# A change to a kernel

A Trainium2 kernel in Tile. Each change is traced through the code before it is run; then its result is given, and at the end why.

## The inputs

From the reference program:

~~~python
D_MODEL = 1024
BATCH = 1
SEQ = 1024
DEPTH = 1
D_SSM = 512
SSM_GROUP = 16
N_SSM_GROUPS = D_SSM // SSM_GROUP
SSM_STATE = 64
D_ATTN = D_MODEL - D_SSM
HEAD_DIM = 64
N_Q_HEADS = D_ATTN // HEAD_DIM
N_KV_HEADS = 2
Q_PER_KV = N_Q_HEADS // N_KV_HEADS
KV_DIM = N_KV_HEADS * HEAD_DIM
D_IN = D_SSM + D_ATTN + 2 * KV_DIM
WINDOW = 128
BLOCK = 128
N_BUCKETS = 32
MAX_DISTANCE = 128
D_FF = 2816
CONV_WIDTH = 3
N_MOD = 6
EPS = 1e-6
NEG_INF = -1e30
kernel_name = "hymba_s5_swa_sink_convffn_adaln"
~~~

The reference program's inputs, by name, type and shape:

~~~text
x: float32 [1, 1024, 1024]
c: float32 [1, 1024]
w_mod: float32 [1, 1024, 6144]
b_mod: float32 [1, 6144]
norm1_w: float32 [1, 1024]
w_in: float32 [1, 1024, 1280]
lam_re: float32 [1, 32, 64]
lam_im: float32 [1, 32, 64]
log_dt: float32 [1, 32]
ssm_b_re: float32 [1, 32, 64, 16]
ssm_b_im: float32 [1, 32, 64, 16]
ssm_c_re: float32 [1, 32, 16, 64]
ssm_c_im: float32 [1, 32, 16, 64]
ssm_d: float32 [1, 512]
w_glu: float32 [1, 512, 512]
b_glu: float32 [1, 512]
q_norm_w: float32 [1, 64]
k_norm_w: float32 [1, 64]
rel_bias: float32 [32, 8]
sinks: float32 [1, 8]
out_norm_ssm: float32 [1, 512]
out_norm_attn: float32 [1, 512]
w_out: float32 [1, 1024, 1024]
norm2_w: float32 [1, 1024]
w_up: float32 [1, 1024, 5632]
conv_w: float32 [1, 3, 5632]
conv_b: float32 [1, 5632]
w_down: float32 [1, 2816, 1024]
~~~

## The kernel

This version passes the check below. Parts that the changes do not touch are left out, as marked.

~~~python
import itertools
import math
from contextlib import ExitStack, contextmanager
import concourse.bass as bass
import concourse.tile as tile
from concourse import mybir
from concourse._compat import with_exitstack
F32 = mybir.dt.float32
F32R = mybir.dt.float32r
I32 = mybir.dt.int32
AF = mybir.ActivationFunctionType
ALU = mybir.AluOpType
ADD, SUB, MUL, MAX, MIN = ALU.add, ALU.subtract, ALU.mult, ALU.max, ALU.min
L = 1024
D = 1024
NG, NP, NH = 32, 64, 16
T = 8
NC_ = L // T
DH = 64
FFT = 22
VW = 383
SMALL = {}
# ... lines 23 to 30 left out
NSMALL = _off
PICK = {
# ... lines 33 to 35 left out
MOD_AT = (12, 14, 15, 13, 10, 12, 14, 12, 14, 10, 13, 15, 15, 15, 15, 12)
def pick(name, i):
    return PICK[name][i % len(PICK[name])]
# ... lines 39 to 41 left out
MAGIC = 12582912.0
# ... lines 43 to 47 left out
PI_LO = 3.1415925
@with_exitstack
def hymba_kernel(ctx, tc, xT, c, wmod, wu, wkvq, small, consts, relb, pq, wglu, wout, wup, wdn, out):
    nc = tc.nc
    pool = ctx.enter_context(tc.tile_pool(name="sb", bufs=1))
    pp = ctx.enter_context(tc.tile_pool(name="ps", bufs=1, space=bass.MemoryType.PSUM))
    dp = ctx.enter_context(tc.tile_pool(name="dr", bufs=1, space=bass.MemoryType.DRAM))
    bank = [pp.tile([128, 512], F32, name=f"bk{i}") for i in range(8)]
    SIZES = {"HA": 2048, "HB": 2048, "S16": 4128, "XQ": 4096}
    def new(tag, dt=F32):
        return pool.tile([128, SIZES.get(tag, 1024)], dt, tag=tag, name="t" + tag)
    class RT:
        def __init__(self, ap):
            self.r = ap
            self.f = ap.bitcast(F32)
        def __getitem__(self, key):
            return RT(self.r[key])
    def newr(tag):
        return RT(new(tag, F32R))
    vec, act, pol, sync = nc.vector, nc.scalar, nc.gpsimd, nc.sync
    class PE:
        def __init__(self):
            self.pinned, self.last = False, None
        def issue(self, f, a, k):
            if not self.pinned:
                return f(*a, **k)
            with (tc.issue_after(self.last) if self.last is not None else ExitStack()):
                i = f(*a, **k)
            self.last = i.ins
            return i
        def matmul(self, *a, **k):
            return self.issue(nc.tensor.matmul, a, k)
        def transpose(self, *a, **k):
            return self.issue(nc.tensor.transpose, a, k)
        @contextmanager
        def pin(self, on):
            was, self.pinned = self.pinned, on
            yield
            self.pinned = was
    pe = PE()
    def tt(eng, o, a, b, op):
        return eng.tensor_tensor(out=o, in0=a, in1=b, op=op)
    def ts(o, a, s1, op0, s2=None, op1=None):
        if s2 is None:
            vec.tensor_scalar(out=o, in0=a, scalar1=s1, scalar2=None, op0=op0)
        else:
            vec.tensor_scalar(out=o, in0=a, scalar1=s1, scalar2=s2, op0=op0, op1=op1)
    def stt(o, a, s, b, op0, op1):
        return vec.scalar_tensor_tensor(out=o, in0=a, scalar=s, in1=b, op0=op0, op1=op1)
    ENG = {"v": vec, "p": pol, "a": act}
    def cpy(e, o, i):
        if e == "a":
            act.copy(o, i)
        else:
            ENG[e].tensor_copy(out=o, in_=i)
    def split(x, src, hi_eng="a", lo_eng="v"):
        hi, lo = x
        cpy(hi_eng, hi.r, src)
        tt(ENG[lo_eng], lo.r, src, hi.f, SUB)
    def mm3(o, a, b, start, stop, chain=False):
        pe.matmul(o, a[0].r, b[0].r, start=start, stop=False, skip_group_check=chain)
        pe.matmul(o, a[0].r, b[1].r, start=False, stop=False, skip_group_check=chain)
        pe.matmul(o, a[1].r, b[0].r, start=False, stop=stop, skip_group_check=chain)
    def sl(x, cols):
        return x[0][:, cols], x[1][:, cols]
    def gh(ap):
        return ap.rearrange("p (g h) -> p g h", h=16)
    def half(t):
        return t[:, 0:512], t[:, 512:1024]
    sm = pool.tile([128, NSMALL], F32, name="sm")
    sync.dma_start(out=sm, in_=small)
    def S(name, j=0, n=None):
        o, w = SMALL[name]
        return sm[:, o + j:o + (w if n is None else j + n)]
    cn = pool.tile([128, 384], F32, name="cn")
    ident, ones, bdiag = cn[:, 0:128], cn[:, 128:256], cn[:, 256:384]
    early = new("S16")
    cact = new("X7")
    sync.dma_start(out=cact, in_=c.partition_broadcast(128))
    act.activation(out=cact, in_=cact, func=AF.Silu)
    cad = dp.tile([1024], F32, name="cad")
    sync.dma_start(out=cad, in_=cact[0:1, :])
    mod = pool.tile([128, 48], F32, name="mod")
    mods = pool.tile([128, 16], F32, name="mods")
    def emit_mod(j, st, ca):
        sync.dma_start(out=st, in_=wmod[j])
        vec.tensor_tensor_reduce(
            out=st, in0=st, in1=ca, scale=1.0, scalar=S("b_mod", j, 1), op0=MUL, op1=ADD,
            accum_out=mod[:, j:j + 1],
        )
    eps = S("eps")
    def rsqrt_mean(o, t_, ps, n):
        act.activation(out=o, in_=ps, func=AF.Abs_reciprocal_sqrt, scale=1.0 / n, bias=eps)
        act.activation(out=t_, in_=o, func=AF.Square, scale=math.sqrt(0.5 / n))
        stt(t_, ps, n * 1e-6, t_, ADD, MUL)
        stt(o, t_, -1.5, o, ADD, MUL)
    ab, na = [0], [3]
    def abank():
        ab[0] = (ab[0] + 1) % na[0]
        return bank[4 + ab[0]]
    sb_ = [0]
    def sbank():
        sb_[0] = (sb_[0] + 1) % 3
        return bank[5 + sb_[0]]
    mb = [0]
    def mbank():
        mb[0] = (mb[0] + 1) % 4
        return bank[mb[0]]
    evc = {}
    def evac(o, i, key):
        evc[key] = evc.get(key, -1) + 1
        cpy(pick("E" + key, evc[key]), o, i)
    def xtiles():
        xq = new("XQ")
        return [xq[:, k * 1024:(k + 1) * 1024] for k in range(4)] + [new(f"X{k}") for k in range(4, 8)]
    Bu = pool.tile([128, 32], F32, name="Bu")
    n1s = pool.tile([128, 8], F32, name="n1s")
    ts(n1s, S("n1w"), -1.0, MUL)
    hT, wus = [], []
    for k in range(8):
        if k < 2:
            t_ = newr(("HA", "HB")[k])
            hT.append((t_[:, 0:1024], t_[:, 1024:2048]))
        else:
            hT.append((newr(f"H{2 * k}"), newr(f"H{2 * k + 1}")))
    wux = newr("XQ")
    jt = new("A12")[:, 0:512]
    xs = [new("X4"), new("X5"), new("X6"), early[:, 3072:4096]]
    wst = None
    for k in range(8):
        xk = xs[k % 4]
        sync.dma_start(out=xk, in_=xT[k])
        emit_mod(8 + k, early[:, (k % 3) * 1024:(k % 3 + 1) * 1024], cact)
        if k % 2 == 0:
            wst = new(("W0", "A10")[k // 2 % 2])
            sync.dma_start(out=wst, in_=wu[k // 2])
        w = half(newr(f"U{k}") if k < 4 else wux[:, (k - 4) * 1024:(k - 3) * 1024])
        wus.append(w)
        split(w, wst[:, (k % 2) * 512:(k % 2) * 512 + 512])
        stt(mods[:, k:k + 1], mod[:, 8 + k:9 + k], 1.0, n1s[:, k:k + 1], ADD, MUL)
        hi, lo = hT[k]
        act.activation(out=hi.r, in_=xk, func=AF.Identity, scale=mods[:, k:k + 1])
        stt(lo.r, xk, mods[:, k:k + 1], hi.f, MUL, SUB)
        sq = new(("A11", "A1")[k % 2])
        act.activation(out=sq, in_=xk, func=AF.Square)
        if k == 0:
            sync.dma_start(out=cn, in_=consts[:, 0:384])
        for h in range(2):
            pe.matmul(bank[6 + h], ones, sq[:, h * 512:h * 512 + 512], start=(k == 0), stop=(k == 7))
        if k == 1:
            Q12, P12, Bs_t = new("W1"), new("U5"), new("U4")
            sync.dma_start(out=Q12, in_=pq[0])
            sync.dma_start(out=P12, in_=pq[1])
        for j in range(6):
            mm3(bank[j], sl(hT[k], slice(j, 1024, T)), w, k == 0, k == 7)
    rstd = new("X6")
    rc = pool.tile([128, 8], F32, name="rc")
    rtmp = new("A11")
    for h in range(2):
        hs = slice(h * 512, h * 512 + 512)
        rsqrt_mean(rstd[:, hs], rtmp[:, hs], bank[6 + h], D)
    for j in range(T):
        pe.matmul(bank[7][:, j:j + 1], rstd[0:1, j:1024:T], ones[0:1, 0:1], start=True, stop=True)
    act.copy(rc, bank[7][:, 0:8])
    U = new("S16")[:, 0:4096]
    Uv = U.rearrange("p (g d h) -> p g d h", d=8, h=16)
    def u_out(j, b):
        if pick("EU", j) == "a":
            act.activation(out=Uv[:, :, 7 - j, :], in_=gh(b), func=AF.Identity, scale=rc[:, j:j + 1])
        else:
            ts(Uv[:, :, 7 - j, :], gh(b), rc[:, j:j + 1], MUL)
    for j in range(6):
        u_out(j, bank[j])
    for j, b in ((6, bank[6]), (7, bank[0])):
        for k in range(8):
            mm3(b, sl(hT[k], slice(j, 1024, T)), wus[k], k == 0, k == 7)
        u_out(j, b)
    mst = [new("X4"), new("X5"), new("A9")]
    for k in range(8):
        emit_mod(k, mst[k % 3], cact)
    shs = pool.tile([128, 16], F32R, name="shs")
    shr = RT(shs.rearrange("p (k s) -> p k s", s=2))
    act.copy(shr.r[:, :, 0], mod[:, 0:8])
    tt(vec, shr.r[:, :, 1], mod[:, 0:8], shr.f[:, :, 0], SUB)
    def shift_u():
        b = mbank()
        for k in range(8):
            s_ = [shs[:, 2 * k + i:2 * k + i + 1].to_broadcast([128, 128]) for i in range(2)]
            pe.matmul(b, s_[0], wus[k][0].r, start=(k == 0), stop=False)
            pe.matmul(b, s_[0], wus[k][1].r, start=False, stop=False)
            pe.matmul(b, s_[1], wus[k][0].r, start=False, stop=(k == 7))
        tmp = new("A11")[:, 0:512]
        tt(vec, gh(tmp), gh(b), S("mod16").rearrange("p (o h) -> p o h", o=1).to_broadcast([128, 32, 16]), MUL)
        vec.tensor_reduce(out=Bu, in_=gh(tmp), axis=mybir.AxisListType.X, op=ADD)
    Q1, Q2 = Q12[:, 0:512], Q12[:, 512:1024]
    P1, P2 = P12[:, 0:512], P12[:, 512:1024]
    Bbt = pool.tile([128, 528], F32, name="Bbt")
    vec.memset(Bbt[:, 512:528], 0.0)
    Bb, Bsw, s5 = Bbt[:, 0:512], Bs_t[:, 0:512], Bs_t[:, 512:1024]
    V = [s5[:, i * 32:(i + 1) * 32] for i in range(12)]
    pwt = s5[:, 384:512]
    PWr = pool.tile([128, 288], F32, name="PWr").rearrange("p (g d) -> p g d", d=9)
    PWi = pool.tile([128, 288], F32, name="PWi").rearrange("p (g d) -> p g d", d=9)
    def dexp(o, x_, n_, r, p):
        ts(n_, x_, 1.0 / LN2, MUL, MAGIC, ADD)
        ts(n_, n_, -MAGIC, ADD)
        stt(r, n_, -LN2_HI, x_, MUL, ADD)
        stt(r, n_, -LN2_LO, r, MUL, ADD)
        ts(p, r, 1.0 / 5040.0, MUL)
        for q in (720.0, 120.0, 24.0, 6.0, 2.0, 1.0):
            stt(p, p, 1.0 / q, r, ADD, MUL)
        ts(n_, n_, 127.0, MIN, -127.0, MAX)
        ts(n_, n_, 127.0, ADD, 8388608.0, MUL)
        vec.tensor_copy(out=r.bitcast(I32), in_=n_)
        stt(o, p, 1.0, r, ADD, MUL)
    lr, dt, mag, th, sn, cs = V[0:6]
    ts(lr, S("lam_re"), -1e-4, MIN)
    li = S("lam_im")
    dexp(dt, S("log_dt"), V[6], V[7], V[8])
    tt(vec, V[9], dt, lr, MUL)
    dexp(mag, V[9], V[6], V[7], V[8])
    tt(vec, th, dt, li, MUL)
    def trig(o, quarter):
        n_, r = V[6], V[7]
        if quarter:
            ts(n_, th, 1.0 / (2 * math.pi), MUL, 0.25, ADD)
            ts(n_, n_, MAGIC, ADD)
        else:
            ts(n_, th, 1.0 / (2 * math.pi), MUL, MAGIC, ADD)
        ts(n_, n_, -MAGIC, ADD)
        stt(r, n_, -TP1, th, MUL, ADD)
        if quarter:
            ts(r, r, HP1, ADD)
        stt(r, n_, -TP2, r, MUL, ADD)
        if quarter:
            ts(r, r, HP2, ADD)
        stt(r, n_, -TP3, r, MUL, ADD)
        ts(r, r, PI_LO, MIN, -PI_LO, MAX)
        act.activation(out=o, in_=r, func=AF.Sin)
# ... lines 287 to 297 left out
    vec.reciprocal(out=den, in_=den)
    ts(am1, ar, -1.0, ADD)
    tt(vec, t0, am1, lr, MUL)
    tt(vec, t1, ai, li, MUL)
    tt(vec, fr, t0, t1, ADD)
    tt(vec, fr, fr, den, MUL)
    tt(vec, t0, ai, lr, MUL)
    tt(vec, t1, am1, li, MUL)
    tt(vec, fi, t0, t1, SUB)
    tt(vec, fi, fi, den, MUL)
    def cpow(dst, n, src, by):
        o = pwt[:, 0:32 * n].rearrange("p (g d) -> p g d", d=n)
        xr, xi = PWr[:, :, src:src + n], PWi[:, :, src:src + n]
        yr = PWr[:, :, by:by + 1].to_broadcast([128, 32, n])
        yi = PWi[:, :, by:by + 1].to_broadcast([128, 32, n])
        dr, di = PWr[:, :, dst:dst + n], PWi[:, :, dst:dst + n]
        tt(vec, dr, xr, yr, MUL)
        tt(vec, o, xi, yi, MUL)
        tt(vec, dr, dr, o, SUB)
        tt(vec, di, xr, yi, MUL)
        tt(vec, o, xi, yr, MUL)
        tt(vec, di, di, o, ADD)
    cpow(2, 1, 1, 1)
    cpow(3, 2, 1, 2)
    cpow(5, 4, 1, 4)
    def bg(v):
        return v.rearrange("p (g o) -> p g o", o=1).to_broadcast([128, 32, 16])
    f2, t2 = V[0], V[1]
    ts(t0, fi, S("nsgn"), MUL)
    ts(f2, fr, S("nsgn"), MUL)
    ts(t2, fi, -1.0, MUL)
    tt(vec, gh(Bb), gh(Q1), bg(fr), MUL)
    tt(vec, gh(jt), gh(Q2), bg(t0), MUL)
    tt(vec, Bb, Bb, jt, ADD)
    tt(vec, gh(Bsw), gh(Q2), bg(f2), MUL)
    tt(vec, gh(jt), gh(Q1), bg(t2), MUL)
    tt(vec, Bsw, Bsw, jt, ADD)
    act.activation(out=P1, in_=P1, func=AF.Identity, scale=S("sgn"))
    act.activation(out=P2, in_=P2, func=AF.Identity, scale=S("neg"))
    def outer(eng, o, tmp, g0, ng, nd, u, v):
        o = o.rearrange("p (g d h) -> p g d h", d=nd, h=16)
        tmp = tmp.rearrange("p (g d h) -> p g d h", d=nd, h=16)
        shp = [128, ng, nd, 16]
        def bx(w_):
            return gh(w_)[:, g0:g0 + ng, :].rearrange("p g (o h) -> p g o h", o=1).to_broadcast(shp)
        def by(w_):
            return w_[:, g0:g0 + ng, 0:nd].rearrange("p g (d o) -> p g d o", o=1).to_broadcast(shp)
        tt(eng, o, bx(u), by(PWr), MUL)
        tt(eng, tmp, bx(v), by(PWi), MUL)
        tt(eng, o, o, tmp, ADD)
    IB = [new(f"A{5 + i}") for i in range(4)]
    hp = ctx.enter_context(ExitStack())
    hp.enter_context(tc.high_priority(0))
    for i in range(4):
        tmp = new("A10") if i == 3 else IB[i + 1]
        outer(vec, IB[i], tmp, 8 * i, 8, 8, Bb, Bsw)
    hp.close()
    CAt = [new(f"A{i}") for i in range(5)]
    for i in range(4):
        outer(vec, CAt[i][:, 0:1008], CAt[i + 1][:, 0:1008], 7 * i, 7, 9, P1, P2)
    for q in range(2):
        outer(vec, CAt[4][:, q * 288:(q + 1) * 288], CAt[4][:, 600:888], 28 + 2 * q, 2, 9, P1, P2)
    def CA(g):
        return CAt[g // 7][:, (g % 7) * 144:(g % 7 + 1) * 144]
    sA, sB = new("X4"), new("X5")
    scr = [(sA[:, 0:512], sB[:, 0:512]), (sA[:, 512:1024], sB[:, 512:1024])]
    kq = pool.tile([128, 1], F32, name="kq")
    stt(kq, S("qw"), 0.125, S("kw"), MUL, MUL)
    kk = newr("XQ")
    KH, KL = [kk[:, 0:1024], kk[:, 1024:2048]], [kk[:, 2048:3072], kk[:, 3072:4096]]
    vtok = new("A11")
    qx = new("X7")
    qn = []
    bcol = pool.tile([128, 6], F32, name="bcol")
    brow = pool.tile([2, 128 * 2], F32, name="brow")
    def head_w(t):
        wst = new("W0")
        sync.dma_start(out=wst, in_=wkvq[t])
        w = (newr(f"U{2 * (t % 2)}"), newr(f"U{2 * (t % 2) + 1}"))
        split(w, wst)
        if t >= 2:
            qn.append(new(("W1", "U4", "U5")[t - 2]) if t < 5 else qx)
        b, b2, r = abank(), abank(), brow[:, (t % 2) * 128:(t % 2 + 1) * 128]
        for k in range(8):
            ks = slice(k * 128, k * 128 + 128)
            pe.matmul(b[0:2, 0:128], shs[:, 2 * k:2 * k + 2], w[0].r[:, ks], start=(k == 0), stop=False)
            pe.matmul(b[0:2, 0:128], shs[:, 2 * k:2 * k + 2], w[1].r[:, ks], start=False, stop=(k == 7))
        vec.tensor_copy(out=r, in_=b[0:2, 0:128])
        with pe.pin(False):
            pe.matmul(b2[:, 0:1], r, ones[0:2, 0:1], start=True, stop=True)
        vec.tensor_copy(out=bcol[:, t:t + 1], in_=b2[:, 0:1])
        return w
    def head_mm(b, w, k, hs):
        mm3(b, sl(w, slice(k * 128, k * 128 + 128)), sl(hT[k], hs), k == 0, k == 7)
    def head_out(t, h, b):
        hs = slice(h * 512, h * 512 + 512)
        dst = (qx if t < 2 else qn[t - 2])[:, hs]
        bc = bcol[:, t:t + 1]
        tt(vec, dst, b, rstd[:, hs], MUL)
        if t == 1:
            act.activation(out=dst, in_=dst, func=AF.Identity, bias=bc)
            b2 = abank()
            for q in range(4):
                pe.transpose(b2[:, q * 128:(q + 1) * 128], dst[:, q * 128:(q + 1) * 128], ident)
            evac(vtok[:, hs], b2, "V")
            return
        sq, rs = scr[h]
        act.activation(out=sq, in_=dst, func=AF.Square, bias=bc)
        b2 = abank()
        pe.matmul(b2, bdiag, sq, start=True, stop=True)
        rsqrt_mean(rs, sq, b2, DH)
        stt(dst, dst, bc, rs, ADD, MUL)
        if t == 0:
            ts(dst, dst, kq, MUL)
            for kv in range(2):
                p0, p1 = slice(kv * 64, kv * 64 + 64), slice(64 - kv * 64, 128 - kv * 64)
                kh, kl = KH[kv][:, hs], KL[kv][:, hs]
                act.copy(kh.r[p0, :], dst[p0, :])
                act.copy(kh.r[p1, :], dst[p0, :])
                tt(vec, kl.r[p0, :], dst[p0, :], kh.f[p0, :], SUB)
                vec.tensor_copy(out=kl.r[p1, :], in_=kl.f[p0, :])
    halves = [slice(0, 512), slice(512, 1024)]
    def head(t):
        w = head_w(t)
        yield
        for h in range(2):
            b = mbank()
            for k in range(8):
                head_mm(b, w, k, halves[h])
                if k == 7:
                    with pe.pin(False):
                        head_out(t, h, b)
                yield
    pst = ExitStack()
    pst.enter_context(pe.pin(True))
    shift_u()
    h0 = itertools.chain(*[head(t) for t in range(4)])
    next(h0)
    WJt = [new(f"A{9 + i}") for i in range(4)]
    def emit_wj(i):
        b = abank()
        for q in range(4):
            g = 4 * i + q
            pe.transpose(b[:, q * 128:(q + 1) * 128], IB[g // 8][:, (g % 8) * 128:(g % 8 + 1) * 128], ident)
        evac(WJt[i // 2][:, (i % 2) * 512:(i % 2 + 1) * 512], b, "W")
    UTt = [None] * 4
    def emit_ut(i):
        if i % 2 == 0:
            UTt[i // 2] = new(f"A{5 + i // 2}")
        b = abank()
        for q in range(4):
            g = 4 * i + q
            pe.transpose(b[:, q * 128:(q + 1) * 128], U[:, g * 128:(g + 1) * 128], ident)
        for q in range(4):
            g = 4 * i + q
            act.activation(out=UTt[i // 2][:, (g % 8) * 128:(g % 8 + 1) * 128], in_=b[:, q * 128:(q + 1) * 128], func=AF.Identity, bias=Bu[:, g:g + 1])
    for i0, n_ in ((0, 4), (4, 2), (6, 2)):
        for i in range(i0, i0 + n_):
            emit_wj(i)
        for i in range(i0, i0 + n_):
            emit_ut(i)
    def UT(g):
        return UTt[g // 8][:, (g % 8) * 128:(g % 8 + 1) * 128]
    def WJ(g):
        return WJt[g // 8][:, (g % 8) * 128:(g % 8 + 1) * 128]
    scan = new("S16")
    SR = scan[:, 0:2064].rearrange("p (g c) -> p g c", c=129)
    SI = scan[:, 2064:4128].rearrange("p (g c) -> p g c", c=129)
    for i in range(4):
        br_, bi_ = abank(), abank()
        for q in range(4):
            for par in range(2):
                g = 2 * (4 * i + q) + par
                ps = slice(par * 64, par * 64 + 64)
                pe.matmul(br_[ps, q * 128:(q + 1) * 128], WJ(g)[:, 0:64], UT(g), start=True, stop=True)
                pe.matmul(bi_[ps, q * 128:(q + 1) * 128], WJ(g)[:, 64:128], UT(g), start=True, stop=True)
        next(h0)
        evac(SR[:, 4 * i:4 * i + 4, 1:129], br_.rearrange("p (g c) -> p g c", c=128), "I")
        if i != 1:
            next(h0)
        evac(SI[:, 4 * i:4 * i + 4, 1:129], bi_.rearrange("p (g c) -> p g c", c=128), "I")
    vec.memset(SR[:, :, 0:1], 0.0)
    vec.memset(SI[:, :, 0:1], 0.0)
    pst.close()
    em, mid = new("A9"), new("A10")
    rb = em[0:32, 128:136]
    mask = em[:, 256:384]
    vd = dp.tile([8, 128 * VW], F32, name="vd")
    vdv = vd.rearrange("h (p v) -> p h v", v=VW)
    sync.dma_start(out=em[0:32, 0:128], in_=consts[0:32, 384:512])
    sync.dma_start(out=rb, in_=relb)
    pol.memset(mask, -1e30)
    kd = dp.tile([16, 32, 240], F32, name="kd")
    kz = em[0:16, 512:624]
    pol.memset(kz, 0.0)
    sync.dma_start(out=kd[:, :, 0:112], in_=kz.rearrange("p (o x) -> p o x", o=1).to_broadcast([16, 32, 112]))
    rbk = [abank(), abank()]
    for h in range(8):
        pe.matmul(rbk[h // 4][:, (h % 4) * 128:(h % 4 + 1) * 128], rb[:, h:h + 1].to_broadcast([32, 128]),
                  em[0:32, 0:128], start=True, stop=True)
    for j in range(2):
        act.copy(mid[:, j * 512:(j + 1) * 512], rbk[j])
    mk = mask.rearrange("p (o v) -> p o v", o=1)
    sync.dma_start(out=vdv[:, :, 0:128], in_=mk.to_broadcast([128, 8, 128]))
    sync.dma_start(out=vdv[:, :, 256:VW], in_=mk[:, :, 0:127].to_broadcast([128, 8, 127]))
    sync.dma_start(out=vdv[:, :, 128:256], in_=mid.rearrange("p (h v) -> p h v", h=8))
    ka = new("A12")
    kav = ka.rearrange("p (i d h) -> p i d h", d=8, h=16)
    for i2 in range(2):
        b = abank()
        for i1 in range(4):
            for q in range(4):
                g = 8 * q + 4 * i2 + i1
                pe.matmul(b[32 * q:32 * q + 32, i1 * 128:(i1 + 1) * 128], Bbt[:, g * 16:g * 16 + 32], CA(g)[:, 0:128],
                          start=True, stop=True, tile_position=(0, 32 * q))
        evac(ka[:, i2 * 512:(i2 + 1) * 512], b, "K")
    ddv = pool.tile([128, 128], F32, name="ddt").rearrange("p (i h) -> p i h", h=16)
    tt(vec, ddv, S("dskip").rearrange("p (i o) -> p i o", o=1).to_broadcast([128, 8, 16]),
       S("eye16").rearrange("p (o h) -> p o h", o=1).to_broadcast([128, 8, 16]), MUL)
    tt(vec, kav[:, :, 0, :], kav[:, :, 0, :], ddv, ADD)
    for q in range(4):
        sync.dma_start(out=kd[:, 8 * q:8 * q + 8, 112:240],
                       in_=ka[32 * q:32 * q + 16, :].rearrange("p (g x) -> p g x", x=128))
    Tb = [new("A9").rearrange("p (h j) -> p h j", h=4), new("A10").rearrange("p (h j) -> p h j", h=4)]
    for kv in range(2):
        flat = vd[4 * kv:4 * kv + 4, 127:127 + 128 * (VW - 1)]
        sync.dma_start(out=Tb[kv], in_=flat.rearrange("h (p v) -> p h v", v=VW - 1)[:, :, 0:256])
    with pe.pin(True):
        for _ in range(17):
            next(h0, None)
    for _ in h0:
        pass
    last = [(t, w, h, mbank()) for t, w in [(t, head_w(t)) for t in (4, 5)] for h in range(2)]
# ... lines 531 to 535 left out
    ep = pool.tile([128, 14 * 16], F32, name="ep")
# ... lines 537 to 541 left out
        vec.tensor_copy(out=er[0][ps, :], in_=PWr[ps, par:32:2, 8])
        vec.tensor_copy(out=ei[0][ps, :], in_=PWi[ps, par:32:2, 8])
# ... lines 544 to 549 left out
    def cmac(l, dst, src, n):
        step = max(1, 512 // n)
        for g0 in range(0, 16, step):
            g1 = min(16, g0 + step)
            shp = [128, g1 - g0, n]
            tp = bank[7][:, 0:(g1 - g0) * n].rearrange("p (g c) -> p g c", c=n)
            e_r = er[l][:, g0:g1].rearrange("p (g o) -> p g o", o=1).to_broadcast(shp)
            e_i = ei[l][:, g0:g1].rearrange("p (g o) -> p g o", o=1).to_broadcast(shp)
# ... lines 558 to 570 left out
    QS = {}
# ... lines 572 to 586 left out
    def WI(g):
        return WIt[g // 16][:, (g % 16) * 128:(g % 16 + 1) * 128]
# ... lines 589 to 592 left out
        vec.tensor_copy(out=a_[64:128], in_=b_[0:64])
# ... lines 594 to 596 left out
    for i in range(8):
        b = bank[int(pick("YB", i))]
        for q in range(4):
            g = 4 * i + q
            o = b[:, q * 128:(q + 1) * 128]
            st = (SI if g % 2 else SR)[:, g // 2, 0:128]
            pe.matmul(o, UT(g), WI(g), start=True, stop=False)
            pe.matmul(o, st, CA(g)[:, 16:144], start=False, stop=True)
        zo = zc[i // 2].rearrange("p (t g h) -> p g t h", t=8, h=16)[:, 4 * (i % 2):4 * (i % 2) + 4]
        yb = b.rearrange("p (g t h) -> p g t h", t=8, h=16)
        gelus.append(act.activation(out=zo, in_=yb, func=AF.Gelu_apprx_tanh).ins)
    zTt = new("S16")
    zT = [zTt[:, m * 1024:(m + 1) * 1024] for m in range(4)]
    for m in range(4):
        zv = zT[m].rearrange("p (c t) -> p t c", t=8)
        for q2 in range(2):
            b = sbank()
            for q in range(4):
                t_ = 4 * q2 + q
                pe.transpose(b[:, q * 128:(q + 1) * 128], zc[m][:, t_ * 128:t_ * 128 + 128], ident)
            evac(zv[:, 4 * q2:4 * q2 + 4, :], b.rearrange("p (t c) -> p t c", t=4), "Z")
    cact2 = new("X4")
    sync.dma_start(out=cact2, in_=cad.partition_broadcast(128))
    for j in range(16, 24):
        emit_mod(j, new(f"X{5 + j % 3}"), cact2)
    zs = {}
    for h in range(2):
# ... lines 624 to 635 left out
    bw = pool.tile([128, 8], F32, name="bw")
# ... lines 637 to 640 left out
    bg2 = pool.tile([128, 4], F32, name="bg2")
    ts(bg2, S("b_glu"), 0.5, MUL)
    for h in range(2):
        hs = slice(h * 512, h * 512 + 512)
        for n in range(4):
            b = sbank()
# ... lines 647 to 649 left out
            act.activation(out=sg, in_=b, func=AF.Tanh, scale=0.5, bias=bg2[:, n:n + 1])
            stt(zT[n][:, hs], sg, 1.0, zT[n][:, hs], ADD, MUL)
        acc, sq = half(new("A8"))
        for n in range(4):
            src = zT[n][:, hs]
            act.activation(out=(sq if n else acc), in_=src, func=AF.Square)
            if n:
                tt(vec, acc, acc, sq, ADD)
        b = sbank()
        pe.matmul(b, ones, acc, start=True, stop=True)
        rsqrt_mean(rss, sq, b, 2048)
        for n in range(4):
            src = zT[n][:, hs]
            stt(src, src, bw[:, n:n + 1], rss, MUL, MUL)
            mx[n, h] = half(newr(f"A{n + 4 * h}"))
            split(mx[n, h], src)
    def branch_norm(h):
# ... lines 667 to 670 left out
        for m in range(1, 4):
            act.activation(out=sq, in_=src[m], func=AF.Square)
            tt(vec, acc, acc, sq, ADD)
        b = bank[(7, 0)[h]]
        pe.matmul(b, ones, acc, start=True, stop=True)
        rsqrt_mean(rs, yt, b, 512)
        for m in range(4):
            yo = (yt, sq)[m % 2]
            stt(yo, src[m], bw[:, 4 + m:5 + m], rs, MUL, MUL)
            mx[4 + m, h] = half(newr(f"H{8 + 4 * h + m}"))
            split(mx[4 + m, h], yo)
    hp = ctx.enter_context(ExitStack())
    hp.enter_context(tc.high_priority(0))
    yT = [[new(f"U{2 * h + j}").rearrange("p (i t) -> p i t", i=2) for j in range(2)] for h in range(2)]
    att = pool.tile([128, 16 * 20], F32, name="att")
    for n in range(8):
        av = bank[2]
        for kv in range(2):
            u = 2 * n + kv
            w_ = 256 if n else 128
            k0 = (n - 1) * 128 if n else 0
            P = new(("H4", "H5", "A12")[u % 3])[:, 0:4 * w_].rearrange("p (i j) -> p i j", i=4)
            PT = new(("H6", "H7")[u % 2])
            m_, ng, su, es, rd = [att[:, 20 * u + 4 * z:20 * u + 4 * z + 4] for z in range(5)]
            for i2 in range(2):
                b = bank[i2]
                for i1 in range(2):
                    o = b[:, i1 * 256:i1 * 256 + w_]
# ... lines 699 to 708 left out
            tt(vec, es, S("sink", 4 * kv, 4), m_, SUB)
            with tc.issue_after(gelus[7]):
                act.activation(out=es, in_=es, func=AF.Exp)
                for i in range(4):
                    act.activation(out=P[:, i, :], in_=P[:, i, :], func=AF.Exp, bias=ng[:, i:i + 1],
                                   accum_out=su[:, i:i + 1])
            tt(vec, rd, su, es, ADD)
            unit.append(vec.reciprocal(out=rd, in_=rd).ins)
            tt(ENG[pick("PM", u)], P, P, rd.rearrange("p (i o) -> p i o", o=1).to_broadcast([128, 4, w_]), MUL)
            nb = w_ // 128
            for kb in range(nb):
                b = bank[3 + kb]
                for i in range(4):
                    pe.transpose(b[:, i * 128:(i + 1) * 128], P[:, i, kb * 128:kb * 128 + 128], ident)
# ... lines 723 to 730 left out
        if n % 4 == 3:
            branch_norm(n // 4)
    hp.close()
    xq = new("XQ")
    x = [xq[:, k * 1024:(k + 1) * 1024] for k in range(4)] + [new(f"X{k}") for k in range(4, 8)]
    ld = [0]
    slots = [("U0", "U1"), ("U4", "U5"), ("U0", "U1")]
    slots += [(("U4", "U5"), ("U2", "U3"), ("U0", "U1"))[i % 3] for i in range(5)]
    def wload(src):
        i = ld[0]
        ld[0] += 1
        st = new("W0" if i < 4 else f"W{i % 2}")
        sync.dma_start(out=(st if len(src.shape) == 2 else st.rearrange("p (d c) -> p d c", d=2)), in_=src)
        w = (newr(slots[i][0]), newr(slots[i][1]))
        split(w, st)
        return w
    n2s = pool.tile([128, 8], F32, name="n2s")
    ts(n2s, S("n2w"), -1.0, MUL)
    wo2 = wout.rearrange("d p (b c) -> b p d c", b=2)
    def proj(d, h, br_i, b, w):
        for k in range(4):
            mm3(b, sl(w, slice((d % 2) * 512 + k * 128, (d % 2) * 512 + k * 128 + 128)), mx[4 * br_i + k, h], k == 0, k == 3)
        hs = slice(h * 512, h * 512 + 512)
        g1 = mod[:, 16 + d:17 + d]
        if br_i == 0:
            i = act.activation(out=x[d][:, hs], in_=b, func=AF.Identity, scale=g1)
            pol.dma_start(out=x[d][:, hs], in_=xT[d][:, hs], accum_op=ADD)
            return i
        return stt(x[d][:, hs], b, g1, x[d][:, hs], MUL, ADD)
    ma = new("S16")
    cact3 = ma[:, 0:1024]
    sync.dma_start(out=cact3, in_=cad.partition_broadcast(128))
    mst = [ma[:, 1024 * i:1024 * i + 1024] for i in (1, 2, 3)]
    order = (4, 5, 6, 7, 0, 1, 2, 3)
    wS = {}
    for i, d in enumerate(order):
        if i % 2 == 0:
            st = new("W0")
            sync.dma_start(out=st.rearrange("p (d c) -> p d c", d=2), in_=wo2[0, :, d:d + 2])
            t_ = newr(("HA", "HB")[(i // 2 + 1) % 2])
            w = (t_[:, 0:1024], t_[:, 1024:2048])
            split(w, st)
        wS[d] = w
        for h in range(2 if d > 3 else 1):
            proj(d, h, 0, bank[5 + h], w)
        for q in (2 * i, 2 * i + 1):
            with tc.issue_after(unit[MOD_AT[q]]):
                emit_mod(24 + q, mst[q % 3], cact3)
    for k in range(8):
        stt(mods[:, 8 + k:9 + k], mod[:, 32 + k:33 + k], 1.0, n2s[:, k:k + 1], ADD, MUL)
    ht, A = {}, {}
    def spots(*tags):
        out_ = []
        for tag in tags:
            t_ = newr(tag)
            out_ += [half(t_[:, i:i + 1024]) for i in range(0, min(4096, SIZES.get(tag, 1024)), 1024)]
        return out_
    def normed(k, h, rs):
        t_ = ht[k, h]
        stt(t_, x[k][:, h * 512:h * 512 + 512], mods[:, 8 + k:9 + k], rs, MUL, MUL)
        act.activation(out=t_, in_=t_, func=AF.Identity, bias=mod[:, 24 + k:25 + k])
    def operand(i, k, v):
        split(A[i][k], v, "a", "v")
# ... lines 794 to 797 left out
    def raw(f, which):
        i = ri[0]
        ri[0] += 1
        t_ = new(raws[i] if i < LEADS else (("X4", "W0"), ("X5", "W1"))[which][f % 2])
        sync.dma_start(out=t_, in_=wup[f + FFT * which])
        wraw[f, which] = half(t_)
    def weight(f, i):
        i_ = wi_[0]
# ... lines 806 to 826 left out
    M = {}
    CHAIN = {6: 1, 7: 1, 4: 1, 3: 5}
    def product(f, i):
        M[f, i] = M[f, CHAIN[i]] if i in CHAIN else free.pop(0)
        b = bank[M[f, i]]
        for k in range(4):
            mm3(b, sl(wp[f, i], slice(k * 128, k * 128 + 128)), A[i][k], k == 0 and i not in CHAIN, k == 3, i in CHAIN)
    xd = [dp.tile([128, 1024], F32, name=f"xd{d}") for d in range(8)]
    gd = [dp.tile([128, 1024], F32, name=f"gd{f}") for f in range(FFT)]
    accs = {}
    def attn_out(d, h):
        hs = slice(h * 512, h * 512 + 512)
        if d == 0:
            accs[h] = half(new(("H6", "A4")[h]))
        acc, sq = accs[h]
        if d % 2 == 0:
            accs["w"] = wload(wo2[1, :, d:d + 2])
        done = proj(d, h, 1, sbank() if h == 0 else mbank(), accs["w"])
        sync.dma_start(out=xd[d][:, hs], in_=x[d][:, hs])
        if d == 0:
            act.activation(out=acc, in_=x[d][:, hs], func=AF.Square)
        else:
            sq = ((sq,) + tuple(spare[h]))[d % 3]
            act.activation(out=sq, in_=x[d][:, hs], func=AF.Square)
            tt(vec, acc, acc, sq, ADD)
        return done.ins
    def rms(h):
        acc, sq = accs[h]
        pe.matmul(bank[4], ones, acc, start=True, stop=True)
        rsqrt_mean(sq, acc, bank[4], D)
        tags = ("H4", "H5", "H6", "H7") if h else ("A0", "A1", "A2", "A3")
        for k, t_ in enumerate([q for tag in tags for q in half(new(tag))]):
            ht[k, h] = t_
        return sq
    lead, LEADS = 2, 4
    pst = ExitStack()
    pst.enter_context(pe.pin(True))
    spare = {0: half(new("H7"))}
    for d in range(8):
        with tc.issue_after(unit[15]):
            attn_out(d, 0)
    for d in range(lead):
        proj(d, 1, 0, sbank(), wS[d])
    rs = rms(0)
    A[1], A[2] = spots("S16"), spots("A9", "A10", "A11", "A12")
    jobs = [lambda k=k: (normed(k, 0, rs), operand(1 + k // 4, k % 4, ht[k, 0])) for k in range(8)]
    jobs += [lambda f=f: (weight(f, 1), weight(f, 2)) for f in range(LEADS)]
    for d in range(lead, 12):
        if d == 4:
            spare[1] = half(new("A7"))
        after = attn_out(d - 4, 1) if d > 3 else proj(d, 1, 0, sbank(), wS[d]).ins
        with tc.issue_after(after):
            if jobs:
                jobs.pop(0)()
# ... lines 881 to 883 left out
    def took(f, i):
        b = bank[M[f, i]]
        if i == 1:
            uv[f] = new("H6" if f % 2 else "A8")
# ... lines 888 to 894 left out
        elif i == 7:
            ug[f] = new("H7")
            c21, c22 = half(ug[f])
            act.copy(c21, b)
            tt(vec, c22, c21, bank[M[f, 5]], ADD)
        elif i == 4:
            act.copy(half(ug[f])[0], b)
# ... lines 902 to 915 left out
    A[5], A[3], A[6] = spots("HA", "HB"), spots("H8", "H9", "H10", "H11"), spots("H12", "H13", "H14", "H15")
# ... lines 917 to 927 left out
    weight(0, 6)
    A[7] = spots("A4", "A5", "A6", "A7")
    for k in range(4):
        operand(7, k, ht[k, 1])
    weight(0, 7)
    for k in range(4):
        tt(vec, ht[k + 4, 1], ht[k + 4, 0], ht[k + 4, 1], SUB)
    A[4] = spots("A0", "A1", "A2", "A3")
    for k in range(4):
        operand(4, k, ht[k + 4, 1])
    weight(0, 4)
    weight(0, 3)
    cw = S("conv_w")
    def conv(t_, tl, src):
        act.activation(out=t_, in_=src, func=AF.Identity, scale=cw[:, 88 + tl:89 + tl], bias=S("conv_b", tl, 1))
        for lag in (1, 2):
            o = 44 * (2 - lag) + tl
            stt(t_[:, lag:1024], src[:, 0:1024 - lag], cw[:, o:o + 1], t_[:, lag:1024], MUL, ADD)
    g2m = mod[:, 40:48]
    homes = [("H4", "H5", "X4", "X5"), ("S16",), ("A9", "A10", "A11", "A12"), ("HA", "HB"),
             ("H12", "H13", "H14", "H15"), ("A4", "A5", "A6", "A7"), ("A0", "A1", "A2", "A3"),
             ("H8", "H9", "H10", "H11"), ("S16",), ("A9", "A10", "A11", "A12"), ("H4", "H5", "X4", "X5")]
    cn_ = {"slot": 0, "split": 0}
    DEST = {1: (0, 0), 2: (0, 0), 3: (1, 0), 6: (1, 0), 5: (1, 1), 7: (1, 1), 4: (0, 1)}
    G, W = {}, {}
    def fetch(p):
        ts_ = [t_[:, i:i + 1024] for tag in homes[p] for t_ in (new(tag),) for i in range(0, min(4096, SIZES.get(tag, 1024)), 1024)]
        for j in range(2):
            sync.dma_start(out=ts_[j], in_=gd[2 * p + j])
            sync.dma_start(out=ts_[2 + j], in_=wdn[2 * p + j])
            for h in range(2):
                G[p, h, j] = ts_[j][:, h * 512:h * 512 + 512]
                W[p, j, h] = ts_[2 + j][:, h * 512:h * 512 + 512]
    def mixed(v):
        r_ = half(newr(SLOTS[cn_["slot"] % len(SLOTS)]))
        cn_["slot"] += 1
        split(r_, v, "a", "vvp"[cn_["split"] % 3])
        cn_["split"] += 1
        return r_
    SLOTS = ("U0", "U1", "U4", "U5", "U2", "U3", "A8", "H7", "H6")
# ... lines 968 to 989 left out
    def mix_next():
        if len(ready) < len(steps):
            c_, i, p = steps[len(ready)]
            ready.append(operands(i, p))
    def put(i, banks, ds, last):
        h, dd = DEST[i]
        for d in ds:
# ... lines 997 to 999 left out
            if (k, h) in touched:
                stt(o, bank[banks[d]], sc, o, MUL, ADD)
            else:
                act.activation(out=o, in_=bank[banks[d]], func=AF.Identity, scale=sc)
                touched.add((k, h))
            if last and i in (2, 3, 7, 4):
# ... lines 1006 to 1012 left out
    AHEAD = 7
    for n_, (f, i) in enumerate(seq):
        if (f, i) not in M:
            product(f, i)
        took(f, i)
        while todo and seq.index(todo[0]) <= n_ + AHEAD and n_ >= 3:
            weight(*todo.pop(0))
        if i == 5 and f == 1:
            pst.close()
        if i == 4:
            tg = new("X7")
            conv(tg, FFT + f, ug[f])
            act.activation(out=tg, in_=tg, func=AF.Silu)
        elif i == 3:
# ... lines 1027 to 1033 left out
            elif 4 <= f < 12:
                with tc.issue_after(kept.ins):
                    emit_mod(36 + f, new("H5"), cact4)
        if f == FFT - 2 and i == 3:
            fetch(0)
# ... lines 1039 to 1043 left out
    xq = new("XQ")
    xo = [xq[:, k * 1024:(k + 1) * 1024] for k in range(4)] + [new(t_) for t_ in ("W0", "W1", "X6", "X7")]
    fetch_at = {5: 3, 8: 4, 12: 5, 16: 6, 24: 7, 28: 8, 33: 9, 46: 10}
    XL = {21: (0, 1, 2, 3), 30: (4, 5, 6, 7)}
    XP = {24: 0, 25: 1, 26: 2, 27: 3, 33: 4, 34: 5, 35: 6, 36: 7}
    xt, pend, touched, banks = {}, None, set(), {}
    np_ = 0
    AH = 3
    for s_, (c_, i, p) in enumerate(steps):
# ... lines 1053 to 1055 left out
        if s_ in fetch_at:
            with tc.issue_after(kept.ins):
                fetch(fetch_at[s_])
        if s_ in XL:
            for k in XL[s_]:
                xt[k] = new(("H4", "H5", "X4", "X5")[k % 4])
                sync.dma_start(out=xt[k], in_=xd[k])
        if s_ in XP:
# ... lines 1064 to 1071 left out
        if not end:
            for d in range(4):
                mm3(bank[now[d]], sl(ready[s_][0], slice(d * 128, d * 128 + 128)), ready[s_][1],
                    p == ps_[0] and new_, p == ps_[-1], not new_)
        elif p == ps_[-1]:
            for d in range(4):
                for j, q_ in enumerate(ps_):
                    w_, g_ = ready[s_ - len(ps_) + 1 + j]
                    mm3(bank[now[d]], sl(w_, slice(d * 128, d * 128 + 128)), g_, False, j == len(ps_) - 1, True)
                put(i, now, (d,), True)
        if p == ps_[1] and pend:
# ... lines 1083 to 1085 left out
def _layout(inp):
# ... lines 1087 to 1090 left out
    def kt(w, cols):
        return w[:, cols].reshape(8, 128, len(cols)).transpose(1, 0, 2).reshape(128, 8 * len(cols))
    w_in = g["w_in"][0]
    tiles = [list(range(1024, 1152)), list(range(1152, 1280))]
# ... lines 1095 to 1099 left out
    def cols(v, n):
        return v.reshape(n, 128).T
    sm = np.zeros((128, NSMALL), f)
    def put(name, a):
        o, w = SMALL[name]
        sm[:a.shape[0], o:o + w] = a
# ... lines 1106 to 1128 left out
    put("mod16", np.tile(np.eye(16, dtype=f), (8, 1)))
    put("eye16", np.tile(np.eye(32, 16, dtype=f), (4, 1)))
# ... lines 1131 to 1161 left out
def kernel(**inputs):
# ... lines 1163 to 1169 left out
    for i, a in enumerate(_layout(inputs)):
        arrays[f"in_{i}_dram"] = a
        args.append(nc.dram_tensor(f"in_{i}_dram", a.shape, _mybir.dt.from_np(a.dtype), kind="ExternalInput").ap())
    args.append(nc.dram_tensor("out_0_dram", (8, 128, 1024), _mybir.dt.float32, kind="ExternalOutput").ap())
    with _tile.TileContext(nc, schedule_with_timeline_sim=True) as tc:
        hymba_kernel(tc, *args)
    r = _run(nc, [arrays], core_ids=[0])
    return _np.ascontiguousarray(r.results[0]["out_0_dram"].reshape(1024, 1024).T)[None]
~~~

## The check

Each version is built for the chip and then run in the instruction-level simulator with its race detector on. The run must end, and the outputs must be finite and agree with the reference within bounds. A version can fail by a data race, a semaphore race, a deadlock, NaN or inf, wrong values, a read of memory that it has not written, or a refusal by the build. The simulator fills memory that was never written with NaN and refuses most reads of bytes that still belong to an earlier tile. Tile gives a tile its slot at its first write; tiles of one tag take their slots in the order in which the code first writes them, while other ready work may be reordered; a deadlock over slots is found when the kernel is built.

## Change 1, to the kernel above

~~~diff
--- before.py
+++ after.py
@@ -140,7 +140,7 @@
         act.activation(out=o, in_=ps, func=AF.Abs_reciprocal_sqrt, scale=1.0 / n, bias=eps)
         act.activation(out=t_, in_=o, func=AF.Square, scale=math.sqrt(0.5 / n))
         stt(t_, ps, n * 1e-6, t_, ADD, MUL)
-        stt(o, t_, -1.5, o, ADD, MUL)
+        return stt(o, t_, -1.5, o, ADD, MUL)
     ab, na = [0], [3]
     def abank():
         ab[0] = (ab[0] + 1) % na[0]
@@ -205,7 +205,7 @@
     rtmp = new("A11")
     for h in range(2):
         hs = slice(h * 512, h * 512 + 512)
-        rsqrt_mean(rstd[:, hs], rtmp[:, hs], bank[6 + h], D)
+        normed1 = rsqrt_mean(rstd[:, hs], rtmp[:, hs], bank[6 + h], D).ins
     for j in range(T):
         pe.matmul(bank[7][:, j:j + 1], rstd[0:1, j:1024:T], ones[0:1, 0:1], start=True, stop=True)
     act.copy(rc, bank[7][:, 0:8])
@@ -222,9 +222,10 @@
         for k in range(8):
             mm3(b, sl(hT[k], slice(j, 1024, T)), wus[k], k == 0, k == 7)
         u_out(j, b)
-    mst = [new("X4"), new("X5"), new("A9")]
-    for k in range(8):
-        emit_mod(k, mst[k % 3], cact)
+    mst = [new("X4"), new("X5"), new("A4")]
+    with tc.issue_after(normed1):
+        for k in range(8):
+            emit_mod(k, mst[k % 3], cact)
     shs = pool.tile([128, 16], F32R, name="shs")
     shr = RT(shs.rearrange("p (k s) -> p k s", s=2))
     act.copy(shr.r[:, :, 0], mod[:, 0:8])
@@ -236,7 +237,7 @@
             pe.matmul(b, s_[0], wus[k][0].r, start=(k == 0), stop=False)
             pe.matmul(b, s_[0], wus[k][1].r, start=False, stop=False)
             pe.matmul(b, s_[1], wus[k][0].r, start=False, stop=(k == 7))
-        tmp = new("A11")[:, 0:512]
+        tmp = new("A9")[:, 0:512]
         tt(vec, gh(tmp), gh(b), S("mod16").rearrange("p (o h) -> p o h", o=1).to_broadcast([128, 32, 16]), MUL)
         vec.tensor_reduce(out=Bu, in_=gh(tmp), axis=mybir.AxisListType.X, op=ADD)
     Q1, Q2 = Q12[:, 0:512], Q12[:, 512:1024]
@@ -344,21 +345,15 @@
             return w_[:, g0:g0 + ng, 0:nd].rearrange("p g (d o) -> p g d o", o=1).to_broadcast(shp)
         tt(eng, o, bx(u), by(PWr), MUL)
         tt(eng, tmp, bx(v), by(PWi), MUL)
-        tt(eng, o, o, tmp, ADD)
+        return tt(eng, o, o, tmp, ADD).ins
     IB = [new(f"A{5 + i}") for i in range(4)]
     hp = ctx.enter_context(ExitStack())
     hp.enter_context(tc.high_priority(0))
     for i in range(4):
         tmp = new("A10") if i == 3 else IB[i + 1]
-        outer(vec, IB[i], tmp, 8 * i, 8, 8, Bb, Bsw)
+        with tc.issue_after(normed1):
+            built = outer(vec, IB[i], tmp, 8 * i, 8, 8, Bb, Bsw)
     hp.close()
-    CAt = [new(f"A{i}") for i in range(5)]
-    for i in range(4):
-        outer(vec, CAt[i][:, 0:1008], CAt[i + 1][:, 0:1008], 7 * i, 7, 9, P1, P2)
-    for q in range(2):
-        outer(vec, CAt[4][:, q * 288:(q + 1) * 288], CAt[4][:, 600:888], 28 + 2 * q, 2, 9, P1, P2)
-    def CA(g):
-        return CAt[g // 7][:, (g % 7) * 144:(g % 7 + 1) * 144]
     sA, sB = new("X4"), new("X5")
     scr = [(sA[:, 0:512], sB[:, 0:512]), (sA[:, 512:1024], sB[:, 512:1024])]
     kq = pool.tile([128, 1], F32, name="kq")
@@ -443,7 +438,7 @@
     UTt = [None] * 4
     def emit_ut(i):
         if i % 2 == 0:
-            UTt[i // 2] = new(f"A{5 + i // 2}")
+            UTt[i // 2] = new(f"A{i // 2}")
         b = abank()
         for q in range(4):
             g = 4 * i + q
@@ -451,11 +446,12 @@
         for q in range(4):
             g = 4 * i + q
             act.activation(out=UTt[i // 2][:, (g % 8) * 128:(g % 8 + 1) * 128], in_=b[:, q * 128:(q + 1) * 128], func=AF.Identity, bias=Bu[:, g:g + 1])
-    for i0, n_ in ((0, 4), (4, 2), (6, 2)):
-        for i in range(i0, i0 + n_):
-            emit_wj(i)
-        for i in range(i0, i0 + n_):
-            emit_ut(i)
+    for i in range(8):
+        emit_ut(i)
+        if i == 3:
+            next(h0)
+    for i in range(8):
+        emit_wj(i)
     def UT(g):
         return UTt[g // 8][:, (g % 8) * 128:(g % 8 + 1) * 128]
     def WJ(g):
@@ -471,7 +467,8 @@
                 ps = slice(par * 64, par * 64 + 64)
                 pe.matmul(br_[ps, q * 128:(q + 1) * 128], WJ(g)[:, 0:64], UT(g), start=True, stop=True)
                 pe.matmul(bi_[ps, q * 128:(q + 1) * 128], WJ(g)[:, 64:128], UT(g), start=True, stop=True)
-        next(h0)
+        if i:
+            next(h0)
         evac(SR[:, 4 * i:4 * i + 4, 1:129], br_.rearrange("p (g c) -> p g c", c=128), "I")
         if i != 1:
             next(h0)
@@ -479,6 +476,16 @@
     vec.memset(SR[:, :, 0:1], 0.0)
     vec.memset(SI[:, :, 0:1], 0.0)
     pst.close()
+    CAt = [new(f"A{i}") for i in (5, 6, 7, 8, 4)]
+    later = ExitStack()
+    later.enter_context(tc.issue_after(built))
+    for i in range(4):
+        outer(vec, CAt[i][:, 0:1008], CAt[i + 1][:, 0:1008], 7 * i, 7, 9, P1, P2)
+    for q in range(2):
+        outer(vec, CAt[4][:, q * 288:(q + 1) * 288], CAt[4][:, 600:888], 28 + 2 * q, 2, 9, P1, P2)
+    later.close()
+    def CA(g):
+        return CAt[g // 7][:, (g % 7) * 144:(g % 7 + 1) * 144]
     em, mid = new("A9"), new("A10")
     rb = em[0:32, 128:136]
     mask = em[:, 256:384]
~~~

### Trace

1. Diff, hunk by hunk.
- `rsqrt_mean` now returns its last `stt`.
- The call over banks 6 and 7 keeps `.ins` as `normed1`.
- The third `mst` tile goes from tag A9 to A4, and `emit_mod(0..7)` runs under `tc.issue_after(normed1)`.
- The `shift_u` scratch goes from A11 to A9.
- `outer` returns the `.ins` of its last op. The four IB builds follow `normed1` and leave `built`.
- The CAt build is removed from its place before `sA`.
- `UTt` moves from A5..A8 to A0..A3.
- All eight `emit_ut` come first, with one `next(h0)` after i = 3, then all eight `emit_wj`.
- In the scan loop the first `next(h0)` is skipped for i = 0.
- CAt is rebuilt after `pst.close()` in tags A5, A6, A7, A8, A4, under `tc.issue_after(built)`.

2. New names. Do `.ins` and the return values exist? `stt` returns the builder's result, and `proj` already hands such a result on for `done.ins`. `tt` returns `eng.tensor_tensor(...)`; the printed kernel does not itself take `.ins` from a `tensor_tensor`, but `vec.reciprocal(...).ins` and `act.activation(...).ins` are taken. All are builder calls returning the same kind of object. The other callers of `rsqrt_mean` ignore its value.

3. Can the edges from `normed1` make a cycle? It is the h = 1 `stt` on VectorE. It needs bank 7 after k = 7, thus `emit_mod(8..15)`, the hT splits and X6 freed by `xs`. None of those comes from `emit_mod(0..7)` or from IB, which are the instructions queued behind it. The edge concerns only that engine, so the weight DMAs inside `emit_mod` stay free. No loop forms.

4. Tag A4. First holder is now `mst[2]`, written for k = 2 and k = 5 by DMA and in place by `tensor_tensor_reduce`. The next holder is `CAt[4]`, first written as the scratch of i = 3 in the CAt loop, far later in the code. The last access of `mst[2]` is `emit_mod(5)`, which needs `cact`, `S("b_mod")`, the DMA and, by its edge, `normed1`, none of which needs CAt. So the slot is released without help from CAt.

5. Tag A9 and tag A11. A9 order: `tmp` of `shift_u`, then `WJt[0]` (first written by `evac` in `emit_wj(0)`), `em`, `Tb[0]`. `tmp` is last read by the `tensor_reduce` into `Bu`. A11 order: `sq` tiles, `rtmp`, `WJt[2]`, then `vtok`. Does `vtok` get written before `WJt[2]`? It is written in `head_out(1, 0, ...)`, so the `next` count decides.

6. Count of `next(h0)`. Each head yields 17 times: one after `head_w`, then 8 per half. Old calls before `pst.close()`: 1, then 2 + 1 + 2 + 2 = 7, total 8. New: 1, 1 after `emit_ut(3)`, then i = 0 gives 1, i = 1 gives 1, i = 2 gives 2, i = 3 gives 2: total 8. The eighth call issues k = 6 of head 0, half 0, so no `head_out` runs inside the region in either version. `vtok` is written at call 26, well after `WJt[2]`. The later 17 calls start from the same position.

7. PSUM banks. `abank` turns over banks 4, 5, 6. `head_w(0)` takes two, the sixteen transposes groups take sixteen, as before, only in another order. `mbank`: `shift_u` takes 1, and the second `next(h0)` takes 2 for the half-0 group. That group stays open while the transposes and scan matmuls run in banks 4..6. Does anything start a group in bank 2 meanwhile? The printed code until the next `mbank()` writes only 4..6, so no `first_mm` clears its bits; the Trainium skill's page on PSUM confines the clearing to the bank of the output.

8. Pinned TensorE order: `shift_u`, `head_w(0)`, UT 0..3, head k = 0, UT 4..7, WJ 0..7, scan. Could this order wait on itself? `emit_ut` needs U, `ident`, a bank, and on ScalarE `Bu`. `Bu` comes from `shift_u`, earlier on the queue. The unpinned `pe.matmul(b2[:, 0:1], r, ...)` must precede the third transposes group, which reuses its bank; it needs only `r`, copied out of the finished `head_w` group, so it can issue. The k = 0 matmul needs `w`, which `head_w`'s own matmuls already needed. WJ needs IB, built on VectorE behind `normed1`; nothing in IB needs UT or head work. The order is acyclic.

9. Tags A0..A3 for `UTt`. A1 previously held the odd `sq` tiles, released after the bank 6 and 7 matmuls at k = 7. A0, A2 and A3 have no earlier printed holder. Each `UTt` is first written by `emit_ut(0)`, `(2)`, `(4)`, `(6)`. Every one of the 32 column blocks of 128 is written: `(g % 8) * 128` for g = 0, 15, 31 gives tile 0 col 0, tile 1 col 896, tile 3 col 896. `UT(g)` still indexes `g // 8`.

10. CAt in A5..A8: does it collide with IB? IB[0..3] are read by `emit_wj`, all traced before CAt. CAt[0]'s first write waits for IB[0]'s release after WJ 0 and 1; CAt[1] is first written as the scratch of i = 0 and waits for WJ 2 and 3. Those transposes need IB, the pinned work ahead of them and bank evacuations, never CAt. `built` is the last IB op on the same engine, earlier in the data flow. If the scheduler takes CAt late, WJ still proceeds, so no slot deadlock.

11. Operands of the moved CAt. `P1`, `P2` live in `P12`, tag U5, and `PWr`, `PWi` in their own tiles. Who rewrites U5 next? `qn` for t = 4, inside `head_w(4)`'s `head_out`, traced after the CAt code, so P12 is not yet released and the order of first writes is kept. Heads 0..3 use U0..U3, W1, U4, X7; U4 held `Bs_t`, which CAt does not read. `cmac` reads `PWr[..., 8]`, unchanged by the move.

12. First readers of CA: the `ka` matmuls `CA(g)[:, 0:128]`, after the new definition, and the `CA(g)[:, 16:144]` matmuls of the YB loop. Groups 0..27 lie in CAt[0..3] at 144 each, filling 1008; groups 28..31 fill 576 of CAt[4], with scratch at 600..888. Scratch does not touch results, and CAt[4] is first scratch at i = 3, then rewritten for q = 0 and 1. All bytes read are written.

13. Later holders. `mx` takes A0..A3 for h = 0 and A4..A7 for h = 1, and `acc` takes A8: all after the YB loop, where both UT and CA end. Lines 531 to 596 are partly left out, so their tags cannot be named here. Both sets, A0..A8, were live across that stretch before the change and still are, and the per-tile ends (UT by 8 groups, CA by 7) fall in mirrored places.

14. Scan tile: S16 waits for U's release, after UT 7; `scan` is first written by the evacuation after that. SR and SI column 0 memsets are untouched. Space: no tag is added or widened.

15. Weighing: no fault was found. The riskiest access is CAt[0..3] overwriting IB's slots, closed by the release after the `emit_wj` transposes that precede it in code; second is the late read of `P12`, closed by U5's next writer being head 4. What stays open is small: left-out lines and the scheduler. The forecast is a pass.

Verdict before the run: it passes the check (chance of passing: 88 in 100).

### Result

The version passed the check. It also gave the right result on a Trainium2 chip.

## Why change 1 passed

A near version deadlocked:

~~~text
DeadlockException: Deadlock detected!
Tile tA5_643 (needed by I-648, InstActivation from kernel.py::448) is waiting for a slot of tag 'A5' of pool 'sb' (bufs=1); all of that tag's slots are held by tA5_561.
Tile tS16_754 (needed by I-845, InstMemset from kernel.py::476) is waiting for a slot of tag 'S16' of pool 'sb' (bufs=1); all of that tag's slots are held by tS16_382.
Tile tA6_660 (needed by I-665, InstActivation from kernel.py::448) is waiting for a slot of tag 'A6' of pool 'sb' (bufs=1); all of that tag's slots are held by tA6_562.
[cut]
~~~

From that version to this one:

~~~diff
--- before.py
+++ after.py
@@ -223,5 +223,5 @@
             mm3(b, sl(hT[k], slice(j, 1024, T)), wus[k], k == 0, k == 7)
         u_out(j, b)
-    mst = [new("X4"), new("X5"), new("A0")]
+    mst = [new("X4"), new("X5"), new("A4")]
     with tc.issue_after(normed1):
         for k in range(8):
@@ -238,5 +238,5 @@
             pe.matmul(b, s_[0], wus[k][1].r, start=False, stop=False)
             pe.matmul(b, s_[1], wus[k][0].r, start=False, stop=(k == 7))
-        tmp = new("A1")[:, 0:512]
+        tmp = new("A9")[:, 0:512]
         tt(vec, gh(tmp), gh(b), S("mod16").rearrange("p (o h) -> p o h", o=1).to_broadcast([128, 32, 16]), MUL)
         vec.tensor_reduce(out=Bu, in_=gh(tmp), axis=mybir.AxisListType.X, op=ADD)
@@ -439,5 +439,5 @@
     def emit_ut(i):
         if i % 2 == 0:
-            UTt[i // 2] = new(f"A{5 + i // 2}")
+            UTt[i // 2] = new(f"A{i // 2}")
         b = abank()
         for q in range(4):
@@ -477,5 +477,5 @@
     vec.memset(SI[:, :, 0:1], 0.0)
     pst.close()
-    CAt = [new(f"A{i}") for i in range(5)]
+    CAt = [new(f"A{i}") for i in (5, 6, 7, 8, 4)]
     later = ExitStack()
     later.enter_context(tc.issue_after(built))
~~~

The riskiest place is the reversed order: all eight `emit_ut` now precede all eight `emit_wj`, on a pinned TensorE order. What keeps it right is `UTt[i // 2] = new(f"A{i // 2}")`: A0..A3 have no earlier holder waiting on that queue.

The near version kept the order but put `UTt` in A5..A8, the tags of `IB`. `UTt[0]`'s activation waits for `IB[0]`'s slot, freed only after `emit_wj(0)` and `emit_wj(1)`. UT groups 0, 1 and 2 take banks 4, 5 and 6; group 3 needs bank 4, held by the stuck activation. The WJ transposes are pinned behind it. The message fits: `tA5_643` and `tA6_660`, both needed by InstActivation, wait on `tA5_561` and `tA6_562` (`IB[0]` and `IB[1]`, the only earlier printed holders of those tags). `tS16_754` waits on `tS16_382`, likely U, whose transposes are stuck too.

The kernel before the change was protected by its `((0, 4), (4, 2), (6, 2))` loop, which emitted the WJ groups that free each `IB` tile first. `CAt` had to leave A0..A3 as well, since UT stays live beside CA in the YB loop.

The rule, one slot per tag and release only after the last access, fits the code (`bufs=1`) and the message.

The trace in hindsight. Steps 8 and 9 decide it together: the pinned order, then free destination tags. Neither says that UT in A5..A8 would lock; step 8's list of what `emit_ut` needs omits the slot, and step 15 ranks `CAt` over `IB` highest.

False: step 3, "It needs bank 7 after k = 7, thus `emit_mod(8..15)`": bank 7 sums `sq`, made from `xk`, through `ones`; the tie runs through the reuse of the `xs` buffers, by the reloads for k = 4..7 and by `rstd` in X6, and that does not reach all of `emit_mod(8..15)`. Step 11, "`cmac` reads `PWr[..., 8]`": the printed lines of `cmac` read `er` and `ei`, whose first entries are copied from that column of `PWr` and `PWi`. Step 14, "first written by the evacuation": the near message has an InstMemset asking for the S16 slot.

Step 13 rested on left-out lines. The pass settles those and the `.ins` doubt for this build.

To carry over. When a change reorders work on a pinned TensorE queue, check for each evacuation's destination tag that the last reader of its previous tile does not stand later on that same queue.
